# A change to a kernel

A Trainium2 kernel in Tile. Each change is traced through the code before it is run; then its result is given, and at the end why.

## The inputs

From the reference program:

~~~python
D_MODEL = 1024
BATCH = 1
SEQ = 512
DEPTH = 2
DEC_BATCH = 1
DEC_SEQ = 1024
PAST_LEN = 128
N_HEADS = 8
N_KV_HEADS = 2
HEAD_DIM = 64
ATT_WIDTH = N_HEADS * HEAD_DIM
KV_WIDTH = N_KV_HEADS * HEAD_DIM
WINDOW = 128
BLOCK = 128
ROPE_DIM = HEAD_DIM // 4
ROPE_THETA = 500000.0
F_GROUPS = 4
F_GROUP_DIM = 128
F_WIDTH = F_GROUPS * F_GROUP_DIM
PLE_DIM = 256
EPS = 1e-6
SPLITS = [ATT_WIDTH, KV_WIDTH, KV_WIDTH, ATT_WIDTH, F_WIDTH, F_WIDTH, D_MODEL, D_MODEL]
IN_WIDTH = sum(SPLITS)
SPLIT_IDX = list(np.cumsum(SPLITS)[:-1])
kernel_name = "hybrid_window_gqa_fnet_gated_encoder"
_drawn_inputs = setup_inputs
def setup_inputs(seed: int = 0) -> dict:
    key = jax.random.key(seed)
    ks = jax.random.split(key, 16)
    f32 = jnp.float32
    nrm = lambda k, shape, scale: jax.random.normal(k, shape, f32) * scale
    return {
        "x_prompt": nrm(ks[0], (BATCH, SEQ, D_MODEL), 1.0),
        "x_sample": nrm(ks[1], (DEC_BATCH, DEC_SEQ, D_MODEL), 1.0),
        "p_prompt": nrm(ks[2], (DEPTH, BATCH, SEQ, PLE_DIM), 1.0),
        "p_sample": nrm(ks[3], (DEPTH, DEC_BATCH, DEC_SEQ, PLE_DIM), 1.0),
        "ln1": 1.0 + nrm(ks[4], (DEPTH, D_MODEL), 0.01),
        "w_in": nrm(ks[5], (DEPTH, D_MODEL, IN_WIDTH), D_MODEL ** -0.5),
        "sink": nrm(ks[6], (DEPTH, N_HEADS), 0.5),
        "w_fmix": nrm(ks[7], (DEPTH, F_GROUPS, F_GROUP_DIM, F_GROUP_DIM), F_GROUP_DIM ** -0.5),
        "w_ao": nrm(ks[8], (DEPTH, ATT_WIDTH, D_MODEL), ATT_WIDTH ** -0.5),
        "w_fo": nrm(ks[9], (DEPTH, F_WIDTH, D_MODEL), F_WIDTH ** -0.5),
        "w_out": nrm(ks[10], (DEPTH, D_MODEL, D_MODEL), 0.5 * D_MODEL ** -0.5),
        "w_pe": nrm(ks[11], (DEPTH, PLE_DIM, D_MODEL), 0.5 * PLE_DIM ** -0.5),
        "ln_pg": 1.0 + nrm(ks[12], (DEPTH, D_MODEL), 0.01),
        "w_pg": nrm(ks[13], (DEPTH, D_MODEL, D_MODEL), D_MODEL ** -0.5),
        "ln_f": 1.0 + nrm(ks[14], (D_MODEL,), 0.01),
    }
def setup_inputs(seed=0):
    import zlib
    import numpy as np
    out = dict(_drawn_inputs(seed))
    spreads = {}
    factors = {'ln1': 8.0, 'sink': 8.0, 'ln_pg': 8.0, 'ln_f': 5.745}
    for name, (base, spread) in spreads.items():
        noise = np.random.default_rng([zlib.crc32(name.encode()), seed]).standard_normal(out[name].shape)
        drawn = base * np.exp(spread * noise) if base else spread * noise
        out[name] = __import__('jax').numpy.asarray(drawn.astype(out[name].dtype))
    for name, factor in factors.items():
        out[name] = (out[name] * factor).astype(out[name].dtype)
    return out
~~~

## The kernel

This version passes the check below. Parts that the changes do not touch are left out, as marked.

~~~python
import math
from contextlib import ExitStack
import numpy as np
import concourse.bass as bass
import concourse.tile as tile
from concourse import mybir
from concourse._compat import with_exitstack
F32 = mybir.dt.float32
F32R = mybir.dt.float32r
I32 = mybir.dt.int32
AF = mybir.ActivationFunctionType
ALU = mybir.AluOpType
PSUM = bass.MemoryType.PSUM
DRAM = bass.MemoryType.DRAM
P = 128
D = 1024
KD = D // P
DEPTH = 2
T = 512
SEQS = ((0, 512, (0,)), (1, 1024, (1, 2)))
CHUNK_SEQ = (0, 1, 1)
CHUNK_POS = (0, 0, 512)
NCH = 3
# ... lines 24 to 31 stand in the diff
    nc = tc.nc
    V, S, G, PE, SY = nc.vector, nc.scalar, nc.gpsimd, nc.tensor, nc.sync
    cpool = ctx.enter_context(tc.tile_pool(name="const", bufs=1))
    sb = ctx.enter_context(tc.tile_pool(name="sb", bufs=1))
    ps = ctx.enter_context(tc.tile_pool(name="ps", bufs=1, space=PSUM))
    dr = ctx.enter_context(tc.tile_pool(name="dr", bufs=1, space=DRAM))
    count, turn = [0], [0]
    def nm(s):
        count[0] += 1
        return f"{s}{count[0]}"
    def sbt(shape, dt, tag, bufs=None):
        return sb.tile(shape, dt, tag=tag, name=nm(tag), bufs=bufs or BUFS[tag])
    def scr():
        return sbt([P, T], F32, "scr")
    def big(shape, dt=F32):
        return sbt(shape, dt, "act")
    def pst(tag):
        return ps.tile([P, T], F32, tag=tag, name=nm(tag), bufs=2)
    def mm_ps():
        turn[0] += 1
        return pst(("mm", "sc", "o")[turn[0] % 3])
    def dram(shape, name):
        return dr.tile(shape, F32, tag=name, name=name)
    def f(t):
        return t.bitcast(F32)
    def hi_lo(hi, lo, src, lo_eng):
        S.copy(hi, src)
        lo_eng.tensor_tensor(lo, src, f(hi), op=ALU.subtract)
    def halves(src, lo_eng):
        t = big([P, 2, T], F32R)
        hi_lo(t[:, 0, :], t[:, 1, :], src, lo_eng)
        return t
    def mm3_steps(out, ws, xs, each):
        n = len(ws)
        for i, ((wh, wl), (xh, xl)) in enumerate(zip(ws, xs)):
            PE.matmul(out, wh, xh, start=i == 0, stop=False)
            PE.matmul(out, wh, xl, start=False, stop=False)
            PE.matmul(out, wl, xh, start=False, stop=i == n - 1)
            if (i + 1) % each == 0 and i + 1 < n:
                yield
    def mm3(out, ws, xs):
        for _ in mm3_steps(out, ws, xs, len(ws)):
            pass
    def const(src, shape, name):
        t = cpool.tile(shape, F32, tag=name, name=name)
        SY.dma_start(t, src)
        return t
    ln_sb = const(ln, [P, 5, KD], "ln_sb")
    mean_sb = cpool.tile([P, 1], F32, tag="mean_sb", name="mean_sb")
    V.memset(mean_sb, 1.0 / D)
    ident_sb = cpool.tile([P, P], F32, tag="ident_sb", name="ident_sb")
    mask_sb = cpool.tile([P, 3 * P], F32, tag="mask_sb", name="mask_sb")
    sink_sb = cpool.tile([P, DEPTH, 8], F32, tag="sink_sb", name="sink_sb")
    nsink_sb = cpool.tile([P, DEPTH, 8], F32, tag="nsink_sb", name="nsink_sb")
    dftc_sb = cpool.tile([P, 2, 2, P], F32R, tag="dftc_sb", name="dftc_sb")
    alt_sb = cpool.tile([P, 2], F32R, tag="alt_sb", name="alt_sb")
    def late_constants():
        SY.dma_start(mask_sb, mask)
        SY.dma_start(sink_sb, sink.partition_broadcast(P))
        V.tensor_scalar_mul(nsink_sb, sink_sb, -1.0)
        raw = big([P, 2, P])
        SY.dma_start(raw, dftc)
        hi_lo(dftc_sb[:, :, 0, :], dftc_sb[:, :, 1, :], raw, V)
        raw = big([P, 2])
        SY.dma_start(raw, alt)
        V.tensor_copy(alt_sb, raw)
    H = [dram([KD, P, T], f"h{c}") for c in range(NCH)]
    Q = [dram([P, 8, T], f"q{c}") for c in range(NCH)]
    K = [dram([P, 2, 2, s[1]], f"k{s[0]}") for s in SEQS]
    VV = [dram([s[1] // P, P, 2 * P], f"v{s[0]}") for s in SEQS]
    U = [dram([4, P, s[1]], f"u{s[0]}") for s in SEQS]
    GU = [dram([8, P, T], f"gu{c}") for c in range(NCH)]
# ... lines 104 to 119 stand in the diff
    def tick():
        due = [e for e in late if e[0] <= 1]
        late[:] = [e for e in late if e[0] > 1]
        for e in late:
# ... lines 124 to 135 stand in the diff
        def add(self, h, eng=G):
            if self.acc is None:
                self.acc = sbt([P, T], F32, "acc")
                S.activation(self.acc, h, AF.Square)
            else:
                sq = scr()
                S.activation(sq, h, AF.Square)
                eng.tensor_tensor(self.acc, self.acc, sq, op=ALU.add)
        def stats(self):
            st = pst("misc")
            for j in range(4):
                PE.matmul(st[:, j : j + 1], self.acc[:, j * P : (j + 1) * P], mean_sb, start=True, stop=True)
            v, r, z = (sbt([P, 4], F32, "tiny") for _ in range(3))
            V.tensor_scalar(v, st[:, 0:4], EPS, None, op0=ALU.add)
            V.tensor_scalar(r.bitcast(I32), v.bitcast(I32), 1, None, op0=ALU.arith_shift_right)
            V.tensor_scalar(r.bitcast(I32), r.bitcast(I32), -1.0, float(0x5F3759DF), op0=ALU.mult, op1=ALU.add)
            for _ in range(3):
                V.scalar_tensor_tensor(z, r, -0.5, r, op0=ALU.mult, op1=ALU.mult)
                V.tensor_tensor(z, z, v, op=ALU.mult)
                V.scalar_tensor_tensor(r, z, 1.5, r, op0=ALU.add, op1=ALU.mult)
            self.r = r
        def scale(self):
            rb_ps, r = pst("misc"), self.r
            for j in range(4):
                PE.transpose(rb_ps[:, j * P : (j + 1) * P], r[:, j : j + 1].to_broadcast([P, P]), ident_sb)
# ... lines 161 to 186 stand in the diff
                PE.transpose(tp[:, j * P : (j + 1) * P], a[:, j * P : (j + 1) * P], ident_sb)
            t = big([P, 4, 4, 64], F32R)
            tv = tp.rearrange("p (j h d) -> p j h d", j=4, h=2)
            S.copy(t[:, :, 0:4:3, :], tv)
# ... lines 191 to 358 stand in the diff
            SY.dma_start(raw, p[l, c].rearrange("k p t -> p k t"))
            return raw
        ws, raws = {}, []
        for k in range(2):
            raws.append(big([P, 2, T]))
            SY.dma_start(raws[-1], w_pe[l, k].rearrange("p (i d) -> p i d", i=2))
        raw = load(0)
        yield
        yield
        for k in range(2):
            for i in range(2):
                ws[k, i] = halves(raws[k][:, i, :], G)
        yield
        for c in range(NCH):
            ts = [halves(raw[:, k, :], V) for k in range(2)]
            parts = [(t[:, 0, :], t[:, 1, :]) for t in ts]
            yield
            for m in range(KD):
                if m == 4 and c + 1 < NCH:
                    raw = load(c + 1)
                o = slice(m % 4 * P, m % 4 * P + P)
                out = pst("sc")
                mm3(out, [(ws[k, m // 4][:, 0, o], ws[k, m // 4][:, 1, o]) for k in range(2)], parts)
                a = scr()
# ... lines 383 to 390 stand in the diff
            return qb, max(qb - 1, 0), min(qb + 2, n_blocks)
        def load(u):
            c, b, kv = units[u]
            s, (qb, k0, k1) = CHUNK_SEQ[c], window(c, b)
            if kv == 0:
                q = big([P, 8, P], F32R)
                SY.dma_start(f(q), Q[c][:, :, b * P : (b + 1) * P])
                blocks[c, b] = dict(q=q)
            kw = big([P, 2, (k1 - k0) * P], F32R)
            SY.dma_start(f(kw), K[s][:, kv, :, k0 * P : k1 * P])
            blocks[c, b][kv] = dict(kw=kw)
            if kv == 0:
                vw = big([P, k1 - k0, 2 * P], F32R)
                SY.dma_start(f(vw), VV[s][k0:k1].rearrange("j p d -> p j d"))
                blocks[c, b]["vw"] = vw
        def scores(u):
            c, b, kv = units[u]
# ... lines 408 to 410 left out
            q, kw = blocks[c, b]["q"], blocks[c, b][kv]["kw"]
            mx, nmx, rs, es, rd = (sbt([P, 4], F32, "stat") for _ in range(5))
            probs = []
            for i in range(4):
                head = 4 * kv + i
                sc = pst("sc")
                for j in range(2):
                    PE.matmul(sc[:, :W], q[:, head, :], kw[:, j, :], start=j == 0, stop=j == 1)
                if i % 2 == 0:
                    t = big([P, 2, W])
                pr, e = t[:, i % 2, :], slice(i, i + 1)
# ... lines 422 to 436 left out
        def values(u):
            c, b, kv = units[u]
            _, k0, k1 = window(c, b)
# ... lines 440 to 446 left out
            ts = []
# ... lines 448 to 481 left out
    def fourier(l, s):
        n_tok, chunks = SEQS[s][1], SEQS[s][2]
        half, quart = n_tok // 2, n_tok // 4
        n = n_tok // 512
        norm, tabs = 1.0 / math.sqrt(n_tok * P), (tab0, tab1)
        def load(g):
            u = big([P, n_tok])
            SY.dma_start(u, U[s][g])
            return u
        def fold(u):
# ... lines 492 to 496 left out
            us = []
# ... lines 498 to 508 left out
        raws = [big([P, 2, n, quart]) for _ in range(2)]
        for i, raw in enumerate(raws):
# ... lines 511 to 513 left out
        wt = halves(wraw, V)
# ... lines 515 to 523 left out
        for raw in raws:
# ... lines 525 to 529 left out
        for g in range(4):
            gs = slice(g * P, (g + 1) * P)
            us, um = folded
# ... lines 533 to 566 left out
            acc = [pst("sc"), pst("sc"), pst("o"), pst("o")]
            for i in range(4):
# ... lines 569 to 576 left out
                yield
            po_sb = big([P, 3, quart + 1])
            pe_sb, s1, s2 = (po_sb[:, i, :] for i in range(3))
            qo_sb = big([P, 3, quart])
            qe_sb, t1, t2 = (qo_sb[:, i, :] for i in range(3))
            S.activation(pe_sb[:, 0:quart:2], acc[0][:, 0:quart:2], AF.Identity, bias=am[:, 0:1])
            S.activation(pe_sb[:, quart:], acc[0][:, quart : quart + 1], AF.Identity, bias=am[:, 0:1], scale=norm)
            S.activation(pe_sb[:, 1::2], acc[0][:, 1:quart:2], AF.Identity, bias=am[:, 1:2])
            S.copy(qe_sb, acc[2][:, :quart])
            V.tensor_tensor(s1[:, :quart], pe_sb[:, :quart], acc[1][:, :quart], op=ALU.add)
            V.tensor_tensor(s2[:, :quart], pe_sb[:, :quart], acc[1][:, :quart], op=ALU.subtract)
            V.tensor_copy(s1[:, quart:], pe_sb[:, quart:])
            V.tensor_tensor(t1, qe_sb, acc[3][:, :quart], op=ALU.add)
            V.tensor_tensor(t2, qe_sb, acc[3][:, :quart], op=ALU.subtract)
            o = big([P, n_tok])
            V.tensor_copy(o[:, 0:1], s1[:, 0:1])
            V.tensor_tensor(o[:, 1 : quart + 1], s1[:, 1:], t1, op=ALU.subtract)
            G.tensor_tensor(o[:, 3 * quart :], s1[:, quart:0:-1], t1[:, ::-1], op=ALU.add)
            V.tensor_tensor(o[:, quart + 1 : half], s2[:, quart - 1 : 0 : -1], t2[:, quart - 2 :: -1], op=ALU.add)
            V.tensor_copy(o[:, half : half + 1], s2[:, 0:1])
            G.tensor_tensor(o[:, half + 1 : 3 * quart], s2[:, 1:quart], t2[:, : quart - 1], op=ALU.subtract)
            yield
            for i, c in enumerate(chunks):
                gu = gus[i]
                oc = o[:, i * T : (i + 1) * T]
                G.tensor_tensor(gu, gu, oc, op=ALU.mult)
                SY.dma_start(FX[c][:, 4 + g, :], gu)
            yield
    def chain(*gens):
        for g in gens:
# ... lines 607 to 653 stand in the diff
    ang = np.arange(1024, dtype=f32)[:, None] * inv[None, :]
    cos, sin = np.cos(ang.astype(np.float64)).T, np.sin(ang.astype(np.float64)).T
    rope = np.zeros((2, P, 1024), np.float64)
    rope[0] = 1.0
    for r in (0, 64):
        rope[0, r : r + 8], rope[0, r + 8 : r + 16] = cos, cos
        rope[1, r : r + 8], rope[1, r + 8 : r + 16] = -sin, sin
    i = np.arange(P)
    mask = np.zeros((P, 3, P), f32)
    mask[:, 0] = np.where(i[None, :] >= i[:, None], 0.0, -1e30)
    mask[:, 2] = np.where(i[None, :] <= i[:, None], 0.0, -1e30)
    def cs(a, n, scale):
# ... lines 666 to 669 left out
        return c * scale, s * scale
    dftc = np.stack(cs(np.outer(i, i), P, 1.0), 1).astype(f32)
    def table(n_tok):
        n, quart = n_tok // 512, n_tok // 4
        out = np.zeros((P, 4, n, quart), np.float64)
        scale = 1.0 / math.sqrt(n_tok * P)
        for par in range(2):
            for t in range(n):
                j = 2 * (t * P + i) + par
                out[:, par, t] = cs(np.outer(j, np.arange(quart)), n_tok, scale)[0]
                out[:, 2 + par, t] = cs(np.outer(j, np.arange(1, quart + 1)), n_tok, scale)[1]
        return out.astype(f32)
    alt = np.stack([np.where(i % 2 == 0, 1.0, -1.0), np.zeros(P)], 1)
    return dict(
        rope=rope.astype(f32), ident=np.eye(P, dtype=f32), mask=mask.reshape(P, 3 * P), dftc=dftc,
        tab0=table(512), tab1=table(1024), alt=alt.astype(f32),
    )
def _columns():
    heads = [h for i in range(4) for h in (i, 4 + i)]
    perm = np.concatenate([np.arange(h * 64, h * 64 + 64) for h in heads])
    q, k, v, ga, uf, gf, mga, mgf = (int(z) for z in np.cumsum([0, 512, 128, 128, 512, 512, 512, 1024]))
    r = np.arange
    cols = [k + r(128), v + r(128), q + perm, ga + perm, uf + r(512), gf + r(512)]
# ... lines 693 to 695 left out
def kernel(**inputs):
    import concourse.bacc as bacc
    from concourse.bass_utils import run_bass_kernel_spmd
    a = {k: np.asarray(v) for k, v in inputs.items()}
    cols, perm = _columns()
    def chunks(prompt, sample):
        t = np.concatenate([prompt, sample], axis=-2)
        t = t.reshape(*t.shape[:-2], NCH, T, t.shape[-1] // P, P)
        return np.ascontiguousarray(np.moveaxis(t, -3, -1))
    def tiles(w):
        d, k, m = w.shape
        return np.ascontiguousarray(w.reshape(d, k // P, P, m // P, P).transpose(0, 3, 2, 1, 4))
    arrays = dict(
        x=chunks(a["x_prompt"][0], a["x_sample"][0]),
        p=chunks(a["p_prompt"][:, 0], a["p_sample"][:, 0]),
        w_in=tiles(a["w_in"][:, :, cols]),
        w_af=tiles(np.concatenate([a["w_ao"][:, perm], a["w_fo"]], axis=1)),
        w_out=tiles(a["w_out"]), w_pe=a["w_pe"].reshape(DEPTH, 2, P, D), w_pg=tiles(a["w_pg"]),
        w_fm=np.ascontiguousarray(a["w_fmix"].transpose(0, 2, 1, 3)),
        ln=np.ascontiguousarray(np.stack([a["ln1"][0], a["ln1"][1], a["ln_pg"][0], a["ln_pg"][1], a["ln_f"]])
                                .reshape(5, KD, P).transpose(2, 0, 1)),
# ... lines 717 to 723 stand in the diff
    args["y"] = nc.dram_tensor("out_y", (NCH, KD, P, T), F32, kind="ExternalOutput").ap()
    with tile.TileContext(nc) as tc:
        trunk(tc, **args)
    r = run_bass_kernel_spmd(nc, [{f"in_{k}": v for k, v in arrays.items()}], core_ids=[0])
    out = np.asarray(r.results[0]["out_y"])
    out = np.ascontiguousarray(np.moveaxis(out, -1, 1)).reshape(NCH * T, D)
    return out[None, :T], out[None, T:]
~~~

## The check

Each version is built for the chip and then run in the instruction-level simulator with its race detector on. The run must end, and the outputs must be finite and agree with the reference within bounds. A version can fail by a data race, a semaphore race, a deadlock, NaN or inf, wrong values, a read of memory that it has not written, or a refusal by the build. The simulator fills memory that was never written with NaN and refuses most reads of bytes that still belong to an earlier tile. Tile gives a tile its slot at its first write; tiles of one tag take their slots in the order in which the code first writes them, while other ready work may be reordered; a deadlock over slots is found when the kernel is built. The race detector takes semaphore waits and drains, with what follows from them, as order. Queue order serves between TensorE's matmuls and transposes, except in the row-tile case below; on another engine it does not order a compute instruction's write after an earlier compute instruction's read, whatever the distance. It also counts as data races, when nothing orders them, two engines on one PSUM bank and 32-partition quadrant, reads included; two matmuls from different row tiles of one tiling mode into one bank and quadrant; and two Pool instructions in which different Q7 cores both read or both write the same 16 partitions, the cores being counted from each operand's start partition. A wait on an engine's compute instruction covers its earlier compute instructions. Most reads of SBUF or PSUM bytes last written under another tensor's name are refused, padding included.

## Change 1, to the kernel above

~~~diff
--- before.py
+++ after.py
@@ -24,8 +24,8 @@
 EPS = 1e-6
 MT_K, MT_V, MT_Q, MT_GA, MT_U, MT_GF, MT_G = 0, 1, 2, 6, 10, 14, 18
 NMT = 34
-RATE, FOURIER, RATE_F = 1.2, 165, 1.1
-BUFS = dict(act=36, scr=9, raw=2, wsp=2, acc=3, rb=3, tiny=12, stat=20)
+PAIR = (1, 2)
+BUFS = dict(act=32, scr=9, raw=4, wt=4, wsp=9, acc=3, rb=3, tiny=12, stat=20)
 @with_exitstack
 def trunk(ctx: ExitStack, tc: tile.TileContext, x, p, w_in, w_af, w_out, w_pe, w_pg, w_fm,
           ln, sink, rope, ident, mask, dftc, tab0, tab1, alt, y):
@@ -104,16 +104,84 @@
     GT = [dram([2 * KD, P, T], f"gt{c}") for c in range(NCH)]
     FX = [dram([P, 8, T], f"fx{c}") for c in range(NCH)]
     PL = [dram([KD, P, T], f"pl{c}") for c in range(NCH)]
-    def load_w(src, pieces=((KD, G),)):
-        raw = sbt([P, KD, P], F32, "raw")
-        t = sbt([P, 2, KD, P], F32R, "wsp")
-        k = 0
-        for n, eng in pieces:
-            r = slice(k, k + n)
-            SY.dma_start(raw[:, r], src[:, r])
-            hi_lo(t[:, 0, r], t[:, 1, r], raw[:, r], eng)
-            k += n
-        return [(t[:, 0, i, :], t[:, 1, i, :]) for i in range(KD)]
+    def load_w(src, eng=G, ks=(0, 4)):
+        n = 4 * len(ks)
+        raw = sbt([P, n, P], F32, "raw")
+        SY.dma_start(raw, src[:, ks[0] : ks[0] + n])
+        out = []
+        for k in range(0, n, 4):
+            t = sbt([P, 2, 4, P], F32R, "wsp")
+            hi_lo(t[:, 0], t[:, 1], raw[:, k : k + 4], eng)
+            out += [(t[:, 0, i, :], t[:, 1, i, :]) for i in range(4)]
+        return out
+    class Pair:
+        ORDER = ("A11", "S2", "S1", "S3", "A12", "A22", "S4")
+        def __init__(self, src0, src1):
+            r0, r1 = (sbt([P, KD, P], F32, "raw") for _ in range(2))
+            SY.dma_start(r0, src0)
+            SY.dma_start(r1, src1)
+            self.a = dict(A11=r0[:, :4], A12=r0[:, 4:], A21=r1[:, :4], A22=r1[:, 4:])
+            self.w = {}
+        def prepare(self, i):
+            a, name = self.a, self.ORDER[i]
+            if i == 1:
+                for s in ("S1", "S2", "S3", "S4"):
+                    a[s] = sbt([P, 4, P], F32, "wt")
+                G.tensor_tensor(a["S1"], a["A21"], a["A22"], op=ALU.add)
+                G.tensor_tensor(a["S2"], a["S1"], a["A11"], op=ALU.subtract)
+                G.tensor_tensor(a["S3"], a["A11"], a["A21"], op=ALU.subtract)
+                G.tensor_tensor(a["S4"], a["A12"], a["S2"], op=ALU.subtract)
+            t = sbt([P, 2, 4, P], F32R, "wsp")
+            hi_lo(t[:, 0], t[:, 1], a[name], V if i % 2 else G)
+            self.w[name] = [(t[:, 0, k, :], t[:, 1, k, :]) for k in range(4)]
+        def all(self):
+            for i in range(7):
+                self.prepare(i)
+            return self
+        def steps(self, x, finish, following):
+            a, b, c = pst("mm"), pst("sc"), pst("o")
+            def product(bank, name, xs, first):
+                for k, ((wh, wl), (xh, xl)) in enumerate(zip(self.w[name], xs)):
+                    for n, (w, v) in enumerate(((wh, xh), (wh, xl), (wl, xh))):
+                        PE.matmul(bank, w, v, start=first and k == 0 and n == 0, stop=k == 3 and n == 2,
+                                  skip_group_check=True)
+            def prepare(i):
+                if following is not None:
+                    following.prepare(i)
+            product(a, "A11", x["B11"], True)
+            s1 = scr()
+            S.copy(s1, a)
+            prepare(0)
+            yield
+            product(b, "S2", x["T2"], True)
+            q = scr()
+            V.tensor_tensor(q, b, s1, op=ALU.add)
+            prepare(1)
+            yield
+            product(c, "S1", x["T1"], True)
+            prepare(2)
+            yield
+            product(b, "S3", x["T3"], False)
+            v = scr()
+            V.tensor_tensor(v, b, s1, op=ALU.add)
+            prepare(3)
+            yield
+            product(a, "A12", x["B21"], False)
+            finish(0, 0, a, False)
+            V.tensor_tensor(v, c, v, op=ALU.add)
+            finish(1, 1, v, True)
+            prepare(4)
+            yield
+            product(b, "A22", x["T4"], False)
+            V.tensor_tensor(s1, b, s1, op=ALU.add)
+            finish(1, 0, s1, True)
+            prepare(5)
+            yield
+            product(c, "S4", x["B22"], False)
+            V.tensor_tensor(q, c, q, op=ALU.add)
+            finish(0, 1, q, True)
+            prepare(6)
+            yield
     late = []
     def after(n, fn):
         late.append([n, fn])
@@ -124,12 +192,6 @@
             e[0] -= 1
         for _, fn in due:
             fn()
-    def split(h, gain, k):
-        t = big([P, 2, T], F32R)
-        g = ln_sb[:, gain, k : k + 1]
-        S.activation(t[:, 0, :], h, AF.Copy, scale=g)
-        V.scalar_tensor_tensor(t[:, 1, :], h, g, f(t[:, 0, :]), op0=ALU.mult, op1=ALU.subtract)
-        return t[:, 0, :], t[:, 1, :]
     class Norm:
         def __init__(self):
             self.acc = None
@@ -161,26 +223,60 @@
             rb = sbt([P, T], F32, "rb")
             V.tensor_copy(rb, rb_ps)
             return rb
-    def project(l, parts, norms, w):
-        rope_sb, rbs = [], []
-        def rope_tables():
-            raws = []
-            for pos in (0, T):
-                raws.append(big([P, 2, T]))
-                SY.dma_start(raws[-1], rope[:, :, pos : pos + T].rearrange("i p t -> p i t"))
-            return raws
-        def roped(out, c):
+    def normed(u, i, k, gain, rb):
+        V.scalar_tensor_tensor(u[:, i, :], u[:, i, :], ln_sb[:, gain, k : k + 1], rb, op0=ALU.mult, op1=ALU.mult)
+    def two(t):
+        return t[:, 0, :], t[:, 1, :]
+    def prompt_parts(us, gain, rb):
+        for k in range(KD):
+            normed(us[k // 2], k % 2, k, gain, rb)
+        return [two(halves(us[k // 2][:, k % 2, :], V)) for k in range(KD)]
+    def pair_parts(x, u1, u2):
+        t1, t2 = scr(), scr()
+        x["B11"].append(two(halves(u1[:, 0, :], V)))
+        G.tensor_tensor(t1, u1[:, 1, :], u1[:, 0, :], op=ALU.subtract)
+        G.tensor_tensor(t2, u2[:, 1, :], t1, op=ALU.subtract)
+        x["T2"].append(two(halves(t2, V)))
+        x["T1"].append(two(halves(t1, V)))
+        G.tensor_tensor(u1[:, 0, :], u2[:, 1, :], u1[:, 1, :], op=ALU.subtract)
+        x["T3"].append(two(halves(u1[:, 0, :], V)))
+        x["B21"].append(two(halves(u2[:, 0, :], V)))
+        G.tensor_tensor(u2[:, 0, :], u2[:, 0, :], t2, op=ALU.subtract)
+        x["T4"].append(two(halves(u2[:, 0, :], V)))
+        x["B22"].append(two(halves(u2[:, 1, :], V)))
+    def empty_pair():
+        return {n: [] for n in ("B11", "T2", "T1", "T3", "B21", "T4", "B22")}
+    def reload(k):
+        us = []
+        for kk in (k, k + 4):
+            u = big([P, 2, T])
+            for i, c in enumerate(PAIR):
+                SY.dma_start(u[:, i, :], H[c][kk])
+            us.append(u)
+        return us
+    def pair_normed(x, gain, rbs, source):
+        for k in range(4):
+            us = source(k)
+            for j in range(2):
+                for i in range(2):
+                    normed(us[j], i, k + 4 * j, gain, rbs[i])
+            yield
+            pair_parts(x, *us)
+            yield
+    class Projection:
+        def __init__(self, l, chunks):
+            self.l, self.rope = l, {}
+            for c in chunks:
+                self.rope[c] = big([P, 2, T])
+                SY.dma_start(self.rope[c], rope[:, :, CHUNK_POS[c] : CHUNK_POS[c] + T].rearrange("i p t -> p i t"))
+        def roped(self, out, c):
             a, b = scr(), scr()
-            V.tensor_tensor(a, out, rope_sb[c][:, 0, :], op=ALU.mult)
+            V.tensor_tensor(a, out, self.rope[c][:, 0, :], op=ALU.mult)
             V.stream_shuffle(b, out, [i + 8 if i < 8 else i - 8 if i < 16 else i for i in range(32)])
-            G.tensor_tensor(b, b, rope_sb[c][:, 1, :], op=ALU.mult)
+            G.tensor_tensor(b, b, self.rope[c][:, 1, :], op=ALU.mult)
             V.tensor_tensor(a, a, b, op=ALU.add)
             return halves(a, V)
-        def scaled(out, c):
-            a = scr()
-            V.tensor_tensor(a, out, rbs[c], op=ALU.mult)
-            return a
-        def transposed(a, c):
+        def transposed(self, a, c):
             s, pos = CHUNK_SEQ[c], CHUNK_POS[c]
             tp = pst("misc")
             for j in range(4):
@@ -191,168 +287,249 @@
             V.tensor_tensor(t[:, :, 1:3, :], tv, f(t[:, :, 0:4:3, :]), op=ALU.subtract)
             SY.dma_start(VV[s][pos // P : pos // P + 4].rearrange("j p d -> p j d"),
                          f(t).rearrange("p j h d -> p j (h d)"))
-        def scale(c):
-            rbs.append(norms[c].scale())
-            t = big([P, 2, T])
-            for i in range(2):
-                V.tensor_tensor(t[:, i, :], raws[CHUNK_POS[c] // T][:, i, :], rbs[c], op=ALU.mult)
-            rope_sb.append(t)
-        def finish(m, c, out):
+        def finish(self, m, c, out, in_sbuf):
             s, pos = CHUNK_SEQ[c], CHUNK_POS[c]
-            if m == 0:
-                scale(c)
+            def copied():
+                if in_sbuf:
+                    return out
+                a = scr()
+                S.copy(a, out)
+                return a
             if m == MT_K:
-                t = roped(out, c)
+                t = self.roped(out, c)
                 for r in (0, 64):
                     for kv in range(2):
                         SY.dma_start(K[s][r : r + 64, kv, :, pos : pos + T], f(t)[64 * kv : 64 * kv + 64])
             elif m == MT_V:
-                a = scaled(out, c)
-                after(1, lambda: transposed(a, c))
+                a = copied()
+                after(1, lambda: self.transposed(a, c))
             elif m < MT_GA:
-                t = roped(out, c)
+                t = self.roped(out, c)
                 to = Q[c].rearrange("(a d) h t -> d a h t", a=2)
                 for kv in range(2):
                     SY.dma_start(to[:, :, 4 * kv + m - MT_Q, :], f(t)[64 * kv : 64 * kv + 64])
             elif MT_U <= m < MT_GF:
-                SY.dma_start(U[s][m - MT_U, :, pos : pos + T], scaled(out, c))
+                SY.dma_start(U[s][m - MT_U, :, pos : pos + T], copied())
             elif m < MT_G:
-                a, b = scaled(out, c), scr()
-                S.activation(b, a, AF.Tanh, scale=0.5)
-                V.scalar_tensor_tensor(b, b, 1.0, a, op0=ALU.add, op1=ALU.mult)
+                b = scr()
+                S.activation(b, out, AF.Tanh, scale=0.5)
+                V.scalar_tensor_tensor(b, b, 1.0, out, op0=ALU.add, op1=ALU.mult)
                 SY.dma_start(GU[c][m - MT_GA if m < MT_U else 4 + m - MT_GF], b)
             else:
-                a = scaled(out, c)
-                S.activation(a, a, AF.Tanh, scale=0.5)
+                a = out if in_sbuf else scr()
+                S.activation(a, out, AF.Tanh, scale=0.5)
                 SY.dma_start(GT[c][m - MT_G], a)
-        raws = rope_tables()
+    def project_prompt(l, parts, w, following):
+        p = Projection(l, (0,))
         for m in range(NMT):
-            following = load_w(w_in[l, m + 1]) if m + 1 < NMT else load_w(w_af[l, 0])
-            for c in range(NCH):
-                first = NCH * m + c
-                out = mm_ps() if first < 6 else pst("mm")
-                yield from mm3_steps(out, w, parts[c], 2)
+            w_next = load_w(w_in[l, m + 1]) if m + 1 < NMT else following()
+            out = mm_ps() if m < 7 else pst("mm")
+            yield from mm3_steps(out, w, parts, 2)
+            tick()
+            p.finish(m, 0, out, False)
+            yield
+            w = w_next
+        handed.append(w)
+    def project_pair(l, x, w, following):
+        p = Projection(l, PAIR)
+        for m in range(0, NMT, 2):
+            w_next = Pair(w_in[l, m + 2], w_in[l, m + 3]) if m + 2 < NMT else None
+            for _ in w.steps(x, lambda i, j, out, sb: p.finish(m + i, PAIR[j], out, sb), w_next):
                 tick()
-                if m == 0:
-                    norms[c].stats()
-                    after(2, lambda c=c, out=out: finish(0, c, out))
+                yield
+            w = w_next
+        handed.append(following())
+    def gate_out(out, in_sbuf, pl, h):
+        a = out if in_sbuf else scr()
+        S.activation(a, out, AF.Tanh, scale=0.5)
+        V.scalar_tensor_tensor(a, a, 1.0, pl, op0=ALU.add, op1=ALU.mult)
+        V.scalar_tensor_tensor(h, a, 0.5, h, op0=ALU.mult, op1=ALU.add)
+    def result(c, hs, r):
+        for m in range(KD):
+            o, h, g = scr(), hs[m], ln_sb[:, 4, m : m + 1]
+            if m % 3 == 2:
+                S.activation(h, h, AF.Copy, scale=g)
+                G.tensor_tensor(o, h, r, op=ALU.mult)
+            else:
+                V.scalar_tensor_tensor(o, h, g, r, op0=ALU.mult, op1=ALU.mult)
+            SY.dma_start(y[c, m], o)
+    def merge_prompt(l, w, following):
+        last = l == DEPTH - 1
+        xs = early.pop(0)
+        merged, hs, norm = [], [], Norm()
+        for m in range(KD):
+            w_next = load_w(w_af[l, m + 1] if m + 1 < KD else w_out[l, 0])
+            ga, gf = scr(), scr()
+            SY.dma_start(ga, GT[0][2 * m])
+            SY.dma_start(gf, GT[0][2 * m + 1])
+            ao = pst("mm")
+            yield from mm3_steps(ao, w[:4], xs[:4], 2)
+            yield
+            V.scalar_tensor_tensor(ga, ga, 1.0, ao, op0=ALU.add, op1=ALU.mult)
+            fo = pst("mm")
+            yield from mm3_steps(fo, w[4:], xs[4:], 2)
+            yield
+            V.scalar_tensor_tensor(gf, gf, 1.0, fo, op0=ALU.add, op1=ALU.mult)
+            if m % 2 == 0:
+                merged.append(big([P, 2, T]))
+            G.tensor_tensor(merged[-1][:, m % 2, :], ga, gf, op=ALU.add)
+            w = w_next
+        xs = [two(halves(merged[k // 2][:, k % 2, :], V)) for k in range(KD)]
+        for m in range(KD):
+            w_next = load_w(w_out[l, m + 1] if m + 1 < KD else w_pg[l, 0])
+            out = pst("mm")
+            yield from mm3_steps(out, w, xs, 2)
+            yield
+            old = scr()
+            SY.dma_start(old, x[0, m] if l == 0 else H[0][m])
+            if m % 2 == 0:
+                hs.append(big([P, 2, T]))
+            h = hs[-1][:, m % 2, :]
+            V.scalar_tensor_tensor(h, out, 0.25, old, op0=ALU.mult, op1=ALU.add)
+            norm.add(h)
+            w = w_next
+        norm.stats()
+        yield
+        yield
+        rb = norm.scale()
+        yield
+        xs = []
+        for k in range(KD):
+            u = scr()
+            V.scalar_tensor_tensor(u, hs[k // 2][:, k % 2, :], ln_sb[:, 2 + l, k : k + 1], rb, op0=ALU.mult, op1=ALU.mult)
+            xs.append(two(halves(u, V)))
+            yield
+        norm = Norm()
+        for m in range(KD):
+            w_next = load_w(w_pg[l, m + 1]) if m + 1 < KD else following()
+            out = pst("mm")
+            yield from mm3_steps(out, w, xs, 2)
+            yield
+            pl, h = scr(), hs[m // 2][:, m % 2, :]
+            SY.dma_start(pl, PL[0][m])
+            gate_out(out, False, pl, h)
+            norm.add(h)
+            if not last:
+                SY.dma_start(H[0][m], h)
+            w = w_next
+        handed.append(w)
+        norm.stats()
+        yield
+        yield
+        rb = norm.scale()
+        if last:
+            result(0, [hs[m // 2][:, m % 2, :] for m in range(KD)], rb)
+        norms[0] = rb
+    def merge_pair(l, w, following):
+        last = l == DEPTH - 1
+        xa, xf = early.pop(0)
+        part, x = {}, empty_pair()
+        tiles = [(j, j + 4) for j in range(4)]
+        jobs = [(h, j, i) for h in range(2) for j in range(4) for i in range(2)]
+        def load(n):
+            h, j, i = jobs[n]
+            return load_w(w_af[l, j + 4 * i], V if n % 2 else G, (4 * h,))
+        for n, (h, j, i) in enumerate(jobs):
+            m = j + 4 * i
+            w_next = load(n + 1) if n + 1 < len(jobs) else Pair(w_out[l, 0], w_out[l, 4])
+            if h == 0:
+                part[m] = big([P, 2, T])
+            if h == 1 and n == len(jobs) - 2:
+                pass
+            for ci, c in enumerate(PAIR):
+                g = scr()
+                SY.dma_start(g, GT[c][2 * m + h])
+                out = mm_ps()
+                mm3(out, w, (xa, xf)[h][ci])
+                to = part[m][:, ci, :]
+                if h == 0:
+                    V.scalar_tensor_tensor(to, g, 1.0, out, op0=ALU.add, op1=ALU.mult)
                 else:
-                    finish(m, c, out)
+                    V.scalar_tensor_tensor(g, g, 1.0, out, op0=ALU.add, op1=ALU.mult)
+                    G.tensor_tensor(to, to, g, op=ALU.add)
                 yield
-            w = following
-        handed.append(w)
-    def merge(l, w):
-        last = l == DEPTH - 1
-        raws, first = early.pop(), early.pop()
-        parts = [first]
-        merged = [[] for _ in range(NCH)]
-        for m in range(KD):
-            following = load_w(w_af[l, m + 1] if m + 1 < KD else w_out[l, 0])
-            for c in range(NCH):
-                ga, gf = scr(), scr()
-                if m == 0 and c + 1 < NCH:
-                    parts.append(split_mixed(raws))
-                    if c == 0:
-                        raws = load_mixed(2)
-                SY.dma_start(ga, GT[c][2 * m])
-                SY.dma_start(gf, GT[c][2 * m + 1])
-                ao, fo = mm_ps(), mm_ps()
-                mm3(ao, w[:4], parts[c][:4])
-                mm3(fo, w[4:], parts[c][4:])
-                V.scalar_tensor_tensor(ga, ga, 1.0, ao, op0=ALU.add, op1=ALU.mult)
-                V.scalar_tensor_tensor(gf, gf, 1.0, fo, op0=ALU.add, op1=ALU.mult)
-                if m % 2 == 0:
-                    merged[c].append(big([P, 2, T]))
-                G.tensor_tensor(merged[c][-1][:, m % 2, :], ga, gf, op=ALU.add)
-            w = following
-        parts = []
-        for c in range(NCH):
-            ts = [halves(merged[c][k // 2][:, k % 2, :], V) for k in range(KD)]
-            parts.append([(t[:, 0, :], t[:, 1, :]) for t in ts])
-        hs, norm, rb = [[] for _ in range(NCH)], [Norm() for _ in range(NCH)], [None] * NCH
-        for m in range(KD):
-            following = load_w(w_out[l, m + 1] if m + 1 < KD else w_pg[l, 0])
-            for c in range(NCH):
-                out = mm_ps()
-                mm3(out, w, parts[c])
+            if n + 1 == len(jobs):
+                w_next.all()
+            if h == 1 and i == 1:
+                pair_parts(x, part[j], part[j + 4])
+            w = w_next
+        norm = [Norm(), Norm()]
+        def out_finish(j):
+            def finish(i, ci, out, in_sbuf):
+                m, c = j + 4 * i, PAIR[ci]
                 old = scr()
-                SY.dma_start(old, x[c, m] if l == 0 else H[c][m])
-                if m % 2 == 0:
-                    hs[c].append(big([P, 2, T]))
-                h = hs[c][-1][:, m % 2, :]
-                V.scalar_tensor_tensor(h, out, 0.25, old, op0=ALU.mult, op1=ALU.add)
-                norm[c].add(h)
-            w = following
-        parts = [None] * NCH
-        for c in range(NCH):
-            parts[c] = [split(hs[c][k // 2][:, k % 2, :], 2 + l, k) for k in range(KD)]
-        norm2, norm = norm, [Norm() for _ in range(NCH)]
-        def finish(m, c, out):
-            if m == 0:
-                rb[c] = norm2[c].scale()
-            pl, a = scr(), scr()
-            SY.dma_start(pl, PL[c][m])
-            V.tensor_tensor(a, out, rb[c], op=ALU.mult)
-            S.activation(a, a, AF.Tanh, scale=0.5)
-            V.scalar_tensor_tensor(a, a, 1.0, pl, op0=ALU.add, op1=ALU.mult)
-            h = hs[c][m // 2][:, m % 2, :]
-            V.scalar_tensor_tensor(h, a, 0.5, h, op0=ALU.mult, op1=ALU.add)
-            norm[c].add(h, V if last and c == NCH - 1 and m > 3 else G)
-            if not last:
-                SY.dma_start(H[c][m], h)
-        def result(c):
-            r = norm[c].scale()
-            for m in range(KD):
-                o, h, g = scr(), hs[c][m // 2][:, m % 2, :], ln_sb[:, 4, m : m + 1]
-                if m % 3 == 2:
-                    S.activation(h, h, AF.Copy, scale=g)
-                    G.tensor_tensor(o, h, r, op=ALU.mult)
+                SY.dma_start(old, x_in[c, m] if l == 0 else H[c][m])
+                V.scalar_tensor_tensor(old, out, 0.25, old, op0=ALU.mult, op1=ALU.add)
+                SY.dma_start(H[c][m], old)
+                norm[ci].add(old)
+            return finish
+        for j in range(4):
+            w_next = Pair(w_out[l, j + 1], w_out[l, j + 5]) if j < 3 else Pair(w_pg[l, 0], w_pg[l, 4])
+            yield from w.steps(x, out_finish(j), w_next)
+            w = w_next
+        rbs = []
+        for n in norm:
+            n.stats()
+        for n in norm:
+            rbs.append(n.scale())
+        x = empty_pair()
+        yield from pair_normed(x, 2 + l, rbs, reload)
+        norm = [Norm(), Norm()]
+        hs = {}
+        def pg_finish(j):
+            def finish(i, ci, out, in_sbuf):
+                m, c = j + 4 * i, PAIR[ci]
+                pl = scr()
+                SY.dma_start(pl, PL[c][m])
+                if last:
+                    if (ci, m) not in hs:
+                        t = big([P, 2, T])
+                        hs[ci, j], hs[ci, j + 4] = t[:, 0, :], t[:, 1, :]
+                    h = hs[ci, m]
                 else:
-                    V.scalar_tensor_tensor(o, h, g, r, op0=ALU.mult, op1=ALU.mult)
-                SY.dma_start(y[c, m], o)
-        groups = ((0, 1), (2,)) if last else (range(NCH),)
-        for n, group in enumerate(groups):
-            for m in range(KD):
-                if m + 1 < KD or n + 1 < len(groups):
-                    alone = last and (m == KD - 1 or n == 1)
-                    following = load_w(w_pg[l, (m + 1) % KD], ((4, G), (4, V)) if alone else ((KD, G),))
-                elif not last:
-                    following = load_w(w_in[l + 1, 0])
-                for c in group:
-                    out = mm_ps()
-                    mm3(out, w, parts[c])
-                    tick()
-                    if m == 0:
-                        norm2[c].stats()
-                        after(min(2, len(group)), lambda c=c, out=out: finish(0, c, out))
-                    else:
-                        finish(m, c, out)
-                w = following
-            if not last:
-                for c in group:
-                    parts[c] = [split(hs[c][k // 2][:, k % 2, :], l + 1, k) for k in range(KD)]
-            elif n == 0:
-                for c in group:
-                    norm[c].stats()
-                    result(c)
-            else:
-                norm[NCH - 1].stats()
-                result(NCH - 1)
-        return parts, norm, w
+                    h = scr()
+                SY.dma_start(h, H[c][m])
+                gate_out(out, in_sbuf, pl, h)
+                norm[ci].add(h)
+                if not last:
+                    SY.dma_start(H[c][m], h)
+            return finish
+        for j in range(4):
+            w_next = Pair(w_pg[l, j + 1], w_pg[l, j + 5]) if j < 3 else None
+            yield from w.steps(x, pg_finish(j), w_next)
+            w = w_next
+        if following is not None:
+            handed.append(following())
+        for n in norm:
+            n.stats()
+        for n, c in zip(norm, PAIR):
+            rb = n.scale()
+            norms[c] = rb
+            if last:
+                result(c, [hs[c - 1, m] for m in range(KD)], rb)
     def load_mixed(c):
         ts = [big([P, 2, T]) for _ in range(4)]
         for k, t in enumerate(ts):
             SY.dma_start(t, FX[c][:, 2 * k : 2 * k + 2, :])
         return ts
-    def split_mixed(raws):
+    def start_merge_prompt():
+        raws = load_mixed(0)
+        yield
         ts = [halves(raws[k // 2][:, k % 2, :], V) for k in range(8)]
-        return [(t[:, 0, :], t[:, 1, :]) for t in ts]
-    def start_merge():
-        raws = load_mixed(0)
-        for _ in range(4):
-            yield
-        early.append(split_mixed(raws))
-        early.append(load_mixed(1))
+        early.append([two(t) for t in ts])
+    def start_merge_pair():
+        out = []
+        for h in range(2):
+            out.append([])
+            for c in PAIR:
+                ps_ = []
+                for k in range(2):
+                    t = big([P, 2, T])
+                    SY.dma_start(t, FX[c][:, 4 * h + 2 * k : 4 * h + 2 * k + 2, :])
+                    ps_ += [two(halves(t[:, i, :], V)) for i in range(2)]
+                    yield
+                out[-1].append(ps_)
+        early.append(out)
     def embed(l):
         def load(c):
             raw = big([P, 2, T])
@@ -383,8 +560,8 @@
                 S.copy(a, out)
                 SY.dma_start(PL[c][m], a)
                 yield
-    def attention(l):
-        units = [(c, b, kv) for c in range(NCH) for b in range(4) for kv in range(2)]
+    def attention(l, chunks):
+        units = [(c, b, kv) for c in chunks for b in range(4) for kv in range(2)]
         blocks = {}
         def window(c, b):
             qb, n_blocks = CHUNK_POS[c] // P + b, SEQS[CHUNK_SEQ[c]][1] // P
@@ -607,47 +784,76 @@
             yield from g
     def run(main, others):
         n, due = 0, 0.0
-        aux, after, rate = others.pop(0)
+        aux, start, rate = others.pop(0) if others else (iter(()), 0, 0.0)
         for _ in main:
             n += 1
             if others and n == others[0][1]:
                 for _ in aux:
                     pass
-                aux, after, rate = others.pop(0)
-            if n >= after:
+                aux, start, rate = others.pop(0)
+            if n >= start:
                 due += rate
                 while due >= 1.0:
                     due -= 1.0
                     next(aux, None)
         for _ in aux:
             pass
-    early, handed = [], []
-    w = load_w(w_in[0, 0], ((2, V), (2, G), (4, G)))
-    xs, parts, norms = [], [], []
-    for c in range(NCH):
-        xs.append([])
+    x_in = x
+    early, handed, norms = [], [], {}
+    def first_parts():
+        us, n = [], Norm()
         for k in range(0, KD, 2):
-            xs[c].append(big([P, 2, T]))
-            if k + c == 0:
-                for i in range(2):
-                    SY.dma_start(xs[c][-1][:, i, :], x[c, i])
-            else:
-                SY.dma_start(xs[c][-1], x[c, k : k + 2].rearrange("k p t -> p k t"))
-        parts.append([split(xs[c][k // 2][:, k % 2, :], 0, k) for k in range(KD)])
-    SY.dma_start(ident_sb, ident)
-    for c in range(NCH):
-        n = Norm()
+            us.append(big([P, 2, T]))
+            for i in range(2):
+                SY.dma_start(us[-1][:, i, :], x[0, k + i])
+        SY.dma_start(ident_sb, ident)
         for k in range(KD):
-            n.add(xs[c][k // 2][:, k % 2, :], V if c == 0 else G)
-        norms.append(n)
+            n.add(us[k // 2][:, k % 2, :], V)
+        n.stats()
+        return prompt_parts(us, 0, n.scale())
+    def next_parts():
+        us = []
+        for k in range(0, KD, 2):
+            us.append(big([P, 2, T]))
+            for i in range(2):
+                SY.dma_start(us[-1][:, i, :], H[0][k + i])
+        return prompt_parts(us, 1, norms[0])
+    def first_pair(into):
+        us, ns = [], [Norm(), Norm()]
+        for k in range(4):
+            us.append([])
+            for kk in (k, k + 4):
+                u = big([P, 2, T])
+                for i, c in enumerate(PAIR):
+                    SY.dma_start(u[:, i, :], x[c, kk])
+                    ns[i].add(u[:, i, :])
+                us[-1].append(u)
+                yield
+        for n in ns:
+            n.stats()
+        yield
+        rbs = [n.scale() for n in ns]
+        yield
+        yield from pair_normed(into, 0, rbs, lambda k: us[k])
+    w = load_w(w_in[0, 0])
+    parts = first_parts()
     late_constants()
     for l in range(DEPTH):
-        run(project(l, parts, norms, w), [
-            (embed(l), 4 * NCH * MT_GA, 1.2),
-            (attention(l), 4 * NCH * MT_U, RATE),
-            (chain(fourier(l, 0), fourier(l, 1), start_merge()), 4 * NCH * MT_U + FOURIER, RATE_F),
+        xs = empty_pair()
+        pair = first_pair(xs) if l == 0 else pair_normed(xs, 1, [norms[c] for c in PAIR], reload)
+        run(project_prompt(l, parts, w, lambda: Pair(w_in[l, 0], w_in[l, 1]).all()), [
+            (embed(l), 2, 1.0),
+            (attention(l, (0,)), 4 * MT_GA + 8, 1.2),
+            (chain(fourier(l, 0), start_merge_prompt(), pair), 4 * MT_GA + 80, 2.5),
         ])
-        parts, norms, w = merge(l, handed.pop())
+        run(project_pair(l, xs, handed.pop(), lambda: load_w(w_af[l, 0])), [])
+        run(merge_prompt(l, handed.pop(), lambda: load_w(w_af[l, 0], G, (0,))), [
+            (chain(attention(l, PAIR), fourier(l, 1), start_merge_pair()), 0, 2.2),
+        ])
+        run(merge_pair(l, handed.pop(), (lambda: load_w(w_in[l + 1, 0])) if l + 1 < DEPTH else None), [])
+        if l + 1 < DEPTH:
+            w = handed.pop()
+            parts = next_parts()
 def _constants():
     f32 = np.float32
     inv = (f32(500000.0) ** (-np.arange(0, 16, 2, dtype=f32) / f32(16))).astype(f32)
@@ -717,7 +923,7 @@
         sink=a["sink"],
         **_constants(),
     )
-    nc = bacc.Bacc("TRN2", target_bir_lowering=False, num_devices=1)
+    nc = bacc.Bacc("TRN2", target_bir_lowering=False, num_devices=1, dynamic_dma_scratch_size=256)
     args = {}
     for name, v in arrays.items():
         args[name] = nc.dram_tensor(f"in_{name}", v.shape, mybir.dt.from_np(v.dtype), kind="ExternalInput").ap()
~~~

### Trace

1. The hunks, in order.
- `BUFS`: `act` 36→32, `raw` 2→4, new `wt`=4, `wsp` 2→9; `PAIR = (1, 2)`.
- `load_w` splits into `[P,2,4,P]` `wsp` tiles. New `Pair`: two `raw`, four `wt`, seven `wsp`, PSUM `mm`/`sc`/`o`, three `scr`.
- `split` removed.
- New `normed`, `prompt_parts`, `pair_parts` (seven `act` tiles per call), `reload`, `pair_normed`, `Projection` (`act` rope tiles).
- `finish` takes PSUM or SBUF. New `project_prompt`, `project_pair`, `merge_prompt`, `merge_pair`, `start_merge_prompt` (eight `act` halves into `early`), `start_merge_pair`.
- `attention` takes `chunks`.
- `run` accepts an empty list; four `run` calls per layer; `first_parts`, `next_parts`, `first_pair`.
- `dynamic_dma_scratch_size=256`.

2. Does SBUF hold the pools? Bytes per partition:
- `act` 32×4096 = 131072; `scr` 9×2048 = 18432; `raw` 4×4096 = 16384; `wt` 4×2048 = 8192; `wsp` 9×4096 = 36864; `acc` and `rb` 6144 each. Sum 223232.
- `tiny` and `stat`: 32 slots of 16 B, at 32 B padding 1024.
- Constants: 160+32+512+1536+64+64+2048+32 = 4448.
- Total 228704, plus 256 of scratch = 228960.

The Trainium skill, page "SBUF — State Buffer", gives 224 KiB active per partition on trn2, which is 229376 B. That leaves a few hundred bytes, provided the scratch shrinks as the argument asks. The largest printed `big` shapes (`[P,2,T]`, `[P,8,P]`, `[P,1024]` among them) are all 4096 B. Every printed DMA is `SY.dma_start`, so none of them writes descriptors into that scratch. PSUM keeps four tags of two banks, eight in all.

3. Are the new operands legal? The `G` instructions in `prepare` read `raw`, `wt` and `wsp`. Those in `pair_parts` read `act` and `scr`, and `G.tensor_tensor(to, to, g, ...)` reads `part` and `scr`. All are SBUF. `V.tensor_tensor(q, b, s1)`, `V.tensor_tensor(v, c, v)` and `V.scalar_tensor_tensor(b, b, 1.0, out, ...)` each take at most one PSUM input. `load_w(..., (4 * h,))` gives n = 4 and slices `src[:, 0:4]` or `src[:, 4:8]`, inside `KD` = 8. No illegal operand appears in these lines.

4. Is the seven-product scheme right? With u1 = (B11, B12) and u2 = (B21, B22): T1 = B12−B11, T2 = B22−T1, T3 = B22−B12, T4 = B21−T2.
- Bank `a`: A11·B11, copied to `s1`, then +A12·B21, which is C11.
- `q` = S2·T2 + `s1`, then + bank `c` holding S1·T1 + S4·B22, which is C12.
- `v` = S2·T2 + S3·T3 + `s1`, then + S1·T1, read before `product(c, "S4", ...)`, which is C22.
- `s1` + S2·T2 + S3·T3 + A22·(B21−T2), which is C21; the flipped sign of T4 turns the usual subtraction into an addition.

Each bank gets one `start=True`, on its first matmul. The Trainium skill, page "PSUM — Partial Sum Buffer", says the written-bits stay set until the next first matmul on that bank and that a synchronised read in mid-group is allowed. So the `first=False` products add, and the algebra is sound.

5. Which `act` tiles live across `project_pair`? The first `run` of layer 0 ends with `chain(fourier(l, 0), start_merge_prompt(), pair)`. `project_prompt` yields 4 times per m, 136 in all, so the chain begins at n = 24+80 = 104, and `for _ in aux: pass` drains it. The code order of first writes on `act` is:
- `load_mixed(0)`: 4 tiles, released once halved.
- `ts = [halves(raws[k // 2][:, k % 2, :], V) for k in range(8)]`: 8 tiles, kept in `early`.
- `first_pair`: 8 `u` tiles.
- `pair_parts` four times: 28 halves.

The 8 are read only after `xs = early.pop(0)` in `merge_prompt`, by `mm3_steps(ao, w[:4], xs[:4], 2)` and `mm3_steps(fo, w[4:], xs[4:], 2)` for every m up to 7. The 28 are read by `w.steps(x, ...)` for all 17 pairs, m = 0 to 32. The need is 8 + 28 = 36, and 38 with the two rope tiles of `Projection(l, PAIR)`, against 32 slots.

6. Slot count by hand, granting that everything from `project_prompt`, `attention` and `fourier` is already released. The start is 8 + 8 = 16.
- k = 0: +7, −2 gives 21.
- k = 1: 26.
- k = 2: B11, T2, T1, T3 bring 30; `u1` frees, 29; B21, T4, B22 bring 32; `u2` frees, 31.
- k = 3: B11 takes slot 32. `x["T2"].append(two(halves(t2, V)))` needs a 33rd.

The holders are 8 `early` tiles, 22 halves, and `u1`, `u2` of k = 3. `u1` is last read by the T3 `halves` and `u2` by the B22 `halves`. Both write `act` tiles that come after T2 in the tag's order, so neither `u` can free first.

7. Can reordering release one of the others? A half such as `x["B11"][0]` is read by pair m = 32, whose `wsp` tiles follow those of pairs 0 to 30 in a ring of 9. Pair 0 holds 7 of them, from `.all()`. Its `S2` tile is released only after `product(b, "S2", x["T2"], True)` has run k = 3, which reads the T2 tile that has no slot; S1, S3, A12, A22 and S4 also need k = 3 halves that come later still. Only A11 can free, so pair m = 2 gets three tiles and the ring stops.

An `early` tile needs the matmuls of `merge_prompt`. Their first weights come from `handed.append(following())` at the end of `project_pair`, behind 16×7 = 112 more `wsp` tiles. The cycle is closed: T2[3] waits for an `act` slot, every holder waits for `wsp` progress or a later `act` tile, and `wsp` waits for T2[3]. The parts of `fourier` and `attention` that are left out cannot release tiles they do not read.

8. The remaining places, briefly.
- `reload` in `merge_pair` reads `H[c][kk]` after `SY.dma_start(H[c][m], old)` has covered m = j and j+4 for j = 0 to 3, so all eight rows are written.
- `next_parts` reads `H[0]`, stored under `if not last`.
- `norms[0]`, `norms[1]`, `norms[2]` hold the three `rb` slots into layer 1, and each has its reader in `prompt_parts` or `pair_normed`.
- `after(1, ...)` for `MT_V` fires at the `tick()` that follows in `project_pair`.
- `hs[c - 1, m]` matches the keys `(ci, j)` and `(ci, j + 4)`.
- The semaphores of the removed `project` and `merge` were generated from tile accesses; no hand-written wait leaves with them.
- `merge_pair` holds 16 halves plus 8 `part` tiles before adding its own 28, a further pressure on `act` that lies after the cycle of step 7.

9. Weighing. The space fits by a few hundred bytes on the stated padding, which leaves a small chance of a refusal for space. Operands and algebra hold. The shortage on `act` follows from printed lines, holds on every schedule, and arises in layer 0 before the first pair can finish. A deadlock over slots is found when the kernel is built, ahead of any race or wrong value in the simulator. The forecast is a deadlock on the `act` tag.

Verdict before the run: it deadlocks (chance of passing: 3 in 100).

### Result

The version deadlocked.

~~~text
DeadlockException: Deadlock detected!
Tile raw702_3423 (needed by I-3425, InstDMACopy from kernel.py::121) is waiting for a slot of tag 'raw' of pool 'sb' (bufs=4); all of that tag's slots are held by raw642_3077, raw643_3078, raw671_3250, raw672_3251.
Tile act633_3032 (needed by I-3033, InstTensorCopy from kernel.py::58) is waiting for a slot of tag 'act' of pool 'sb' (bufs=32); all of that tag's slots are held by act539_2689, act540_2692, act541_2695, act542_2698, act543_2701, act544_2704, act545_2707, act546_2710, act566_2780, act573_2804, act590_2879, act591_2884, act592_2887, act593_2891, act594_2894, act595_2898, act596_2901, act599_2916, act600_2921, act601_2924, act602_2928, act603_2931, act604_2935, act605_2938, act609_2956, act610_2961, act611_2964, act612_2968, act613_2971, act614_2975, act615_2978, act632_3027.
Tile wsp661_3184 (needed by I-3185, InstTensorCopy from kernel.py::58) is waiting for a slot of tag 'wsp' of pool 'sb' (bufs=9); all of that tag's slots are held by wsp623_3000, wsp624_3003, wsp625_3006, wsp626_3009, wsp627_3012, wsp628_3015, wsp654_3123, wsp655_3138, wsp657_3155.
Tile wt682_3291 (needed by I-3295, InstTensorTensor from kernel.py::133) is waiting for a slot of tag 'wt' of pool 'sb' (bufs=4); all of that tag's slots are held by wt653_3118, wt679_3288, wt680_3289, wt681_3290.
If the tiles on a line above must be live at the same time, raise bufs= for their tag or give some of them another tag.
  line 931, in kernel: with tile.TileContext(nc) as tc:
~~~

## Trying a fix

Steps 5 to 7 found it: act633 is T2 of k = 3. Its 32 holders are act539 to act546 from `start_merge_prompt`, 22 halves and two `u` tiles. A repair must keep those eight out of `project_pair`; loading them in `merge_prompt` costs no slot.

~~~diff
--- before.py
+++ after.py
@@ -356,4 +356,5 @@
     def merge_prompt(l, w, following):
         last = l == DEPTH - 1
+        yield from start_merge_prompt()
         xs = early.pop(0)
         merged, hs, norm = [], [], Norm()
@@ -845,5 +846,5 @@
             (embed(l), 2, 1.0),
             (attention(l, (0,)), 4 * MT_GA + 8, 1.2),
-            (chain(fourier(l, 0), start_merge_prompt(), pair), 4 * MT_GA + 80, 2.5),
+            (chain(fourier(l, 0), pair), 4 * MT_GA + 80, 2.5),
         ])
         run(project_pair(l, xs, handed.pop(), lambda: load_w(w_af[l, 0])), [])
~~~

Without the eight early tiles, `project_pair` holds 28 halves and two rope tiles, leaving two of 32 for short uses. `FX[0]` is complete before `merge_prompt` reads it. A tight later place is the third pair's `pg_finish` in the last layer: 28 halves plus six `hs` tiles, saved only because the fourth pair's A11 product frees four B11 halves. That place, the left-out lines of `fourier`, and the few hundred spare bytes are the risks. Chance of passing: 57 in 100.

The patched version passed the check.

The run confirms that the delayed start removes the shortage and that both layers build and run; the patched version was not run on a chip. It cures the fault, giving up the overlap of `start_merge_prompt` with the first `run`. "must keep those eight out" is too strong: late in pair m = 32 halves are already free. "costs no slot" is false: twelve tiles are taken. "saved only because" is false: S2 and S1 also free halves.

## Why change 1 failed

Tiles of one tag are first written in code order, and a tile waits while all `bufs` slots of its tag are held by tiles whose last readers have not run. The message states the second half, the check's rules the first. In the kernel before the change, `start_merge` also filled `early` ahead of its reader, but the matmuls of `project` that read the 24 tiles of `parts` needed none of those tiles, so their slots could be freed first. The change put 28 halves after the eight early ones, and made the reader of the eight wait for a phase that needs all 28.

The `hi_lo` copy that the message blames stands unchanged; the later start gives it a slot. This removes the overlap of lifetimes, so it is a cure.

On a chip. The build stops while the instructions are being ordered, so no program exists and nothing reaches a chip.

The trace in hindsight. Step 6 decided it: 8 + 22 + 2 holders match the message.

Step 7 is false in "pair m = 2 gets three tiles": by the numbering it likely gets four. Its own A11 tile is released, wsp654, wsp655 and wsp657 stay held, and the fifth, wsp661, waits.

Step 8 is false in "holds 16 halves plus 8 `part` tiles before adding its own 28": the eight `xa` halves are last read at h = 0, so 8 + 8 remain. The patched version keeps `merge_pair` unchanged and builds.

Step 2 guessed the padding and the scratch size; the patched version has the same `BUFS`, so the space fits.

To carry over. When a change moves a prefetch that keeps tiles ahead of a long phase, puts a phase between a prefetch and its reader, or lowers `bufs` for a shared tag, count the tiles of that tag whose last reader lies beyond each new first write. Where the count with the new tile passes `bufs`, ask whether the last reader of any holder can run without the new tile. It is a deadlock only if each of them needs it, directly or indirectly, as here through a later tile of the tag or through another tag's slots.
